# A change to a kernel

A Trainium2 kernel in Tile. Each change is traced through the code before it is run; then its result is given, and at the end why.

## The inputs

From the reference program:

~~~python
D_MODEL = 2048
BATCH = 1
SEQ = 256
DEPTH = 1
POOL_WINDOWS = (2, 4, 8, 16)
N_POOL_GROUPS = len(POOL_WINDOWS)
POOL_WIDTH = D_MODEL // 2
POOL_GROUP = POOL_WIDTH // N_POOL_GROUPS
HEAD_DIM = 128
ATTN_WIDTH = D_MODEL // 2
ATTN_HEADS = ATTN_WIDTH // HEAD_DIM
MOBA_BLOCK = 256
MOBA_TOPK = 3
Q_CHUNK = 64
IN_PROJ_WIDTH = POOL_WIDTH + 3 * ATTN_WIDTH + 2 * D_MODEL
N_GROUPS = 4
EXPERTS_PER_GROUP = 4
N_EXPERTS = N_GROUPS * EXPERTS_PER_GROUP
EXPERT_TOPK = 2
D_EXPERT = D_MODEL // 2
RMS_EPS = 1e-6
NEG_INF = -1e30
kernel_name = "hybrid_pool_moba_hmoe_block"
_drawn_inputs = setup_inputs
def setup_inputs(seed: int = 0) -> dict:
    key = jax.random.key(seed)
    ks = jax.random.split(key, 18)
    f32 = jnp.float32
    L = DEPTH
    def nrm(k, shape, scale):
        return jax.random.normal(k, shape, f32) * scale
    return {
        "x": nrm(ks[0], (BATCH, SEQ, D_MODEL), 1.0),
        "norm_mix": 1.0 + nrm(ks[1], (L, D_MODEL), 0.02),
        "w_in": nrm(ks[2], (L, D_MODEL, IN_PROJ_WIDTH), D_MODEL ** -0.5),
        "w_pool": nrm(ks[3], (L, N_POOL_GROUPS, POOL_GROUP, POOL_GROUP), POOL_GROUP ** -0.5),
        "pool_scale": 1.0 + nrm(ks[4], (L, POOL_WIDTH), 0.02),
        "w_branch_pool": nrm(ks[5], (L, POOL_WIDTH, D_MODEL), POOL_WIDTH ** -0.5),
        "w_branch_attn": nrm(ks[6], (L, ATTN_WIDTH, D_MODEL), ATTN_WIDTH ** -0.5),
        "w_out": nrm(ks[7], (L, D_MODEL, D_MODEL), D_MODEL ** -0.5),
        "norm_ffn": 1.0 + nrm(ks[8], (L, D_MODEL), 0.02),
        "w_r_group": nrm(ks[9], (L, D_MODEL, N_GROUPS), D_MODEL ** -0.5),
        "b_r_group": nrm(ks[10], (L, N_GROUPS), 0.01),
        "w_r_expert": nrm(ks[11], (L, N_GROUPS, D_MODEL, EXPERTS_PER_GROUP), D_MODEL ** -0.5),
        "b_r_expert": nrm(ks[12], (L, N_GROUPS, EXPERTS_PER_GROUP), 0.01),
        "w_gate": nrm(ks[13], (L, N_EXPERTS, D_MODEL, D_EXPERT), D_MODEL ** -0.5),
        "w_up": nrm(ks[14], (L, N_EXPERTS, D_MODEL, D_EXPERT), D_MODEL ** -0.5),
        "w_down": nrm(ks[15], (L, N_EXPERTS, D_EXPERT, D_MODEL), D_EXPERT ** -0.5),
        "norm_final": 1.0 + nrm(ks[16], (D_MODEL,), 0.02),
    }
def setup_inputs(seed=0):
    import zlib
    import numpy as np
    out = dict(_drawn_inputs(seed))
    spreads = {}
    factors = {'norm_mix': 4.903,
     'pool_scale': 2.81,
     'norm_ffn': 7.661,
     'b_r_group': 27.344,
     'b_r_expert': 22.725,
     'norm_final': 24.525}
    for name, (base, spread) in spreads.items():
        noise = np.random.default_rng([zlib.crc32(name.encode()), seed]).standard_normal(out[name].shape)
        drawn = base * np.exp(spread * noise) if base else spread * noise
        out[name] = __import__('jax').numpy.asarray(drawn.astype(out[name].dtype))
    for name, factor in factors.items():
        out[name] = (out[name] * factor).astype(out[name].dtype)
    return out
~~~

## The kernel

This version passes the check below.

~~~python
import math
from contextlib import ExitStack
import numpy as np
import concourse.bass as bass
import concourse.tile as tile
from concourse import mybir
from concourse._compat import with_exitstack
from concourse.bass import ds
F32 = mybir.dt.float32
F32R = mybir.dt.float32r
I32 = mybir.dt.int32
U32 = mybir.dt.uint32
BF16 = mybir.dt.bfloat16
AF = mybir.ActivationFunctionType
ALU = mybir.AluOpType
AX = mybir.AxisListType
PSUM = bass.MemoryType.PSUM
P = 128
D = 2048
S = 256
NT = S // P
KD = D // P
PW = 1024
HD = 128
NH = 8
NE = 16
NG = 4
DE = 1024
WINDOWS = (2, 4, 8, 16)
EPS = 1e-6
CAP = 64
NP = NE // 2
BIG = 1e30
KC = 4
CH = KC * 512
NRAW, NXW, NLW = 4, 11, 4
RW = 32
NBUSY = 40
NWARM = 16
@with_exitstack
def block_kernel(ctx, tc, A):
    nc = tc.nc
    out = A["out"]
    pe, act, dve, pool, sp = nc.tensor, nc.scalar, nc.vector, nc.gpsimd, nc.sync
    const = ctx.enter_context(tc.tile_pool(name="const", bufs=1))
    acc = const.tile([P, NT, D], F32, name="acc")
    ident = const.tile([P, P], F32, name="ident")
    tri = const.tile([P, 2, P], BF16, name="tri")
    iota = const.tile([P, CAP + 1], F32, name="iota")
    sel4 = const.tile([P, RW], F32, name="sel4")
    gmix = const.tile([P, KD], F32, name="gmix")
    gffn = const.tile([P, KD], F32, name="gffn")
    pscale = const.tile([P, 8], F32, name="pscale")
    br = const.tile([P, RW], F32, name="br")
    st = const.tile([P, 64], F32, name="st")
    halfc = const.tile([P, 2], F32, name="halfc")
    posm = const.tile([P, NT, NE], F32, name="posm")
    W = const.tile([P, NT, NE], F32, name="W")
    ovf = const.tile([P, 1], I32, name="ovf")
    wraw = ctx.enter_context(tc.tile_pool(name="wraw", bufs=NRAW))
    ps = ctx.enter_context(tc.tile_pool(name="ps", bufs=2, space=PSUM))
    def pmm(shape=(P, 512), **k):
        return ps.tile(list(shape), F32, name="mm", bufs=4, **k)
    def ptp(shape=(P, 512)):
        return ps.tile(list(shape), F32, name="tp", bufs=2)
    def psc(shape=(P, 512)):
        return ps.tile(list(shape), F32, name="sc", bufs=2)
    act.dma_start(out=gmix, in_=A["norm_mix"])
    pool.memset(halfc, -0.5)
    def sum_eps(ssq, v):
        dve.tensor_reduce(v, ssq, AX.X, ALU.add)
        dve.tensor_scalar(v, v, 1.0 / D, EPS, ALU.mult, ALU.add)
    def rms(part, v0, rstd, k):
        v, y, z = (st[:, c + k:c + k + 1] for c in (40, 42, 44))
        pool.tensor_scalar(v, part, 1.0 / D, v0, ALU.mult, ALU.add)
        pool.tensor_tensor(y, v, halfc[:, 0:1], ALU.pow)
        pool.tensor_tensor(z, y, y, ALU.mult)
        pool.tensor_tensor(z, z, v, ALU.mult)
        pool.tensor_scalar(z, z, -0.5, 1.5, ALU.mult, ALU.add)
        pool.tensor_tensor(rstd, y, z, ALU.mult)
    dense = ctx.enter_context(ExitStack())
    d8 = [dense.enter_context(tc.tile_pool(name=f"d8{i}", bufs=1, side="right")) for i in range(4)]
    dw, dn = (dense.enter_context(tc.tile_pool(name=n, bufs=2, side="right")) for n in ("dw", "dn"))
    astack = ExitStack()
    atp = astack.enter_context(tc.tile_pool(name="atp", bufs=2, side="right"))
    xstack = ExitStack()
    xp = xstack.enter_context(tc.tile_pool(name="xp", bufs=1))
    xh = xp.tile([P, KD, S], F32R, name="xh")
    xl = xp.tile([P, KD, S], F32R, name="xl")
    dist = atp.tile([P, 384], F32, name="dist", bufs=1)
    warm = atp.tile([P, 256], BF16, name="warm", bufs=1)
    dve.memset(warm, 1.0)
    wps = psc((P, 256))
    for _ in range(NWARM):
        pe.matmul(wps, warm[:, 0:P], warm, start=True, stop=True)
    wr = dn.tile([P, KD, RW], F32, name="wr", bufs=1)
    def act8(i, name, dtype, shape):
        return d8[i].tile(list(shape), dtype, name=name, tag="act8", bufs=1)
    def t2(name, shape=(P, 512), dtype=F32):
        return dn.tile(list(shape), dtype, name=name, tag="t2", bufs=4)
    def split_raw(src, parts):
        raw = wraw.tile([P, CH], F32, name="raw")
        n = CH // parts
        for i in range(parts):
            c = slice(i * n, (i + 1) * n)
            sp.dma_start(out=raw[:, c], in_=src[:, c])
        res = []
        for h in range(2):
            wh = dw.tile([P, CH // 2], F32R, name="wh", bufs=2)
            wl = dw.tile([P, CH // 2], F32R, name="wl", bufs=2)
            m = min(n, CH // 2)
            for i in range(CH // 2 // m):
                c = slice(i * m, (i + 1) * m)
                o = slice(h * CH // 2 + i * m, h * CH // 2 + (i + 1) * m)
                act.copy(wh[:, c], raw[:, o])
                dve.tensor_tensor(wl[:, c], raw[:, o], wh[:, c].bitcast(F32), ALU.subtract)
            res.append((wh.rearrange("p (k n) -> p k n", n=512), wl.rearrange("p (k n) -> p k n", n=512)))
        return res
    def project(src, nchunk, stat, before=None, loaded=None, parts=1, after=None):
        res = [pmm() for _ in range(NT)]
        K = nchunk * KC
        for c in range(nchunk):
            if before is not None:
                before(c)
            halves = split_raw(src[c], parts)
            if loaded is not None:
                loaded(c)
            def high(ki, t):
                k = c * KC + ki
                w = halves[ki // 2][0][:, ki % 2]
                pe.matmul(res[t], stat(0, k, t), w, start=(k == 0), stop=False)
                pe.matmul(res[t], stat(1, k, t), w, start=False, stop=False)
            def low(ki, t):
                k = c * KC + ki
                pe.matmul(res[t], stat(0, k, t), halves[ki // 2][1][:, ki % 2], start=False, stop=(k == K - 1))
            if after is not None and c == nchunk - 1:
                for t in range(NT):
                    for h in range(2):
                        for f in (high, low):
                            for ki in range(2):
                                f(2 * h + ki, t)
                    after(res, t)
            else:
                for h in range(2):
                    for f in (high, low):
                        for ki in range(2):
                            for t in range(NT):
                                f(2 * h + ki, t)
        return res
    rstd = st[:, 2:4]
    xt = [act8(1 + i, f"xt{i}", F32, (P, 8, S)) for i in range(2)]
    def turned(k):
        return xt[k // 8][:, k % 8]
    def load_xt(c, eng, n):
        for i in range(n):
            k = slice(4 * c % 8 + 4 // n * i, 4 * c % 8 + 4 // n * (i + 1))
            eng.dma_start(out=xt[c // 2][:, k], in_=A["x_t"][c, :, 4 // n * i:4 // n * (i + 1)])
    def split_x(c):
        for k in range(4 * c, 4 * c + 4):
            act.activation(xh[:, k], turned(k), AF.Copy, scale=gmix[:, k:k + 1])
            dve.scalar_tensor_tensor(xl[:, k], turned(k), gmix[:, k:k + 1], xh[:, k].bitcast(F32),
                                     op0=ALU.mult, op1=ALU.subtract)
    def x_first(c):
        if c == 0:
            load_xt(0, act, 2)
            split_x(0)
    def x_next(c):
        if c + 1 < 4:
            load_xt(c + 1, sp, 1)
            split_x(c + 1)
        if c in (1, 2):
            for t in range(NT):
                h = slice((c - 1) * 1024, c * 1024)
                sp.dma_start(out=acc[:, t, h], in_=A["x"][t, :, h])
    def row_norm():
        for t in range(NT):
            for c in range(4):
                junk = t2("junk")
                act.activation(junk, acc[:, t, c * 512:(c + 1) * 512], AF.Square,
                               accum_out=st[:, 8 + 4 * t + c:9 + 4 * t + c])
            sum_eps(st[:, 8 + 4 * t:11 + 4 * t], st[:, 48 + t:49 + t])
            rms(st[:, 11 + 4 * t:12 + 4 * t], st[:, 48 + t:49 + t], rstd[:, t:t + 1], t)
    def xstat(part, k, t):
        return (xl if part else xh)[:, k, t * P:(t + 1) * P]
    win = A["w_in"]
    def in_block(nb, **kw):
        return project([win[nb, c] for c in range(4)], 4, xstat, **kw)
    band = wraw.tile([P, 4, 384], F32, name="raw")
    wpool = wraw.tile([P, 4, 2, 256], F32, name="raw")
    u = act8(0, "u", F32, (P, NT, PW))
    for b in range(2):
        r = in_block(b, before=x_first, loaded=x_next, parts=4) if b == 0 else in_block(b)
        if b == 0:
            row_norm()
        for t in range(NT):
            act.activation(u[:, t, b * 512:(b + 1) * 512], r[t], AF.Copy, scale=rstd[:, t:t + 1])
        if b == 0:
            sp.dma_start(out=wpool, in_=A["w_pool"])
            sp.dma_start(out=band, in_=A["c_band"])
            sp.dma_start(out=ident, in_=A["c_ident"])
            pool.dma_start(out=pscale, in_=A["pool_scale"])
            pool.dma_start(out=dist, in_=A["c_dist"])
            pool.dma_start(out=iota, in_=A["c_iota"])
            trif = t2("trif", (P, 2, P))
            pool.dma_start(out=trif, in_=A["c_tri"])
            pool.tensor_copy(tri, trif)
            pool.dma_start(out=sel4, in_=A["c_sel"])
            pool.dma_start(out=gffn, in_=A["norm_ffn"])
            pool.dma_start(out=wr, in_=A["w_r"])
            pool.dma_start(out=br, in_=A["b_r"].partition_broadcast(P))
    yph = xp.tile([P, 8, S], F32R, name="yph")
    ypl = xp.tile([P, 8, S], F32R, name="ypl")
    for g in range(4):
        mx = t2("mx", (P, 2, S))
        for j in range(2):
            c = 2 * g + j
            pm = psc((P, S))
            pe.matmul(pm, u[:, 0, c * P:(c + 1) * P], band[:, g, 0:256], start=True, stop=False)
            pe.matmul(pm[:, P:S], u[:, 1, c * P:(c + 1) * P], band[:, g, 256:384], start=False, stop=True)
            act.copy(mx[:, j], pm)
        for j in range(2):
            c = 2 * g + j
            pm = psc((P, S))
            for kk in range(2):
                pe.matmul(pm, wpool[:, g, kk, j * P:(j + 1) * P], mx[:, kk], start=(kk == 0), stop=(kk == 1))
            act.activation(yph[:, c], pm, AF.Copy, scale=pscale[:, c:c + 1])
            dve.scalar_tensor_tensor(ypl[:, c], pm, pscale[:, c:c + 1], yph[:, c].bitcast(F32),
                                     op0=ALU.mult, op1=ALU.subtract)
    qT = act8(1, "qT", F32, (P, NH, S))
    kT = act8(2, "kT", F32, (P, NH, S))
    v = act8(3, "v", F32, (P, NT, PW))
    for dst, b0 in ((qT, 2), (kT, 4)):
        for b in range(2):
            r = in_block(b0 + b)
            for t in range(NT):
                tmp = t2("qk")
                act.activation(tmp, r[t], AF.Copy, scale=rstd[:, t:t + 1])
                tp = ptp((P, 4, P))
                for h in range(4):
                    pe.transpose(tp[:, h], tmp[:, h * P:(h + 1) * P], ident)
                dve.tensor_copy(dst[:, 4 * b:4 * b + 4, t * P:(t + 1) * P], tp)
    for b in range(2):
        r = in_block(6 + b)
        for t in range(NT):
            act.activation(v[:, t, b * 512:(b + 1) * 512], r[t], AF.Copy, scale=rstd[:, t:t + 1])
    oh = xp.tile([P, NH, S], F32R, name="oh")
    ol = xp.tile([P, NH, S], F32R, name="ol")
    scale = HD ** -0.5
    for h in range(NH):
        slope = 2.0 ** (-8.0 * (h + 1) / NH)
        sc = psc((P, 384))
        pe.matmul(sc[:, 0:P], qT[:, h, 0:P], kT[:, h, 0:P], start=True, stop=True)
        pe.matmul(sc[:, P:384], qT[:, h, P:S], kT[:, h, :], start=True, stop=True)
        a = atp.tile([P, 384], F32, name="att", bufs=3)
        dve.scalar_tensor_tensor(a, dist, -slope / scale, sc, op0=ALU.mult, op1=ALU.add)
        sm = atp.tile([P, 8], F32, name="sm", bufs=4)
        dve.tensor_reduce(sm[:, 0:1], a[:, 0:P], AX.X, ALU.max)
        dve.tensor_reduce(sm[:, 1:2], a[:, P:384], AX.X, ALU.max)
        dve.tensor_scalar(sm[:, 2:4], sm[:, 0:2], -scale, None, ALU.mult)
        act.activation(a[:, 0:P], a[:, 0:P], AF.Exp, bias=sm[:, 2:3], scale=scale, accum_out=sm[:, 4:5])
        act.activation(a[:, P:384], a[:, P:384], AF.Exp, bias=sm[:, 3:4], scale=scale, accum_out=sm[:, 5:6])
        dve.reciprocal(sm[:, 6:8], sm[:, 4:6])
        dve.tensor_scalar(a[:, 0:P], a[:, 0:P], sm[:, 6:7], None, ALU.mult)
        dve.tensor_scalar(a[:, P:384], a[:, P:384], sm[:, 7:8], None, ALU.mult)
        tp = ptp((P, 384))
        pe.transpose(tp[:, 0:P], a[:, 0:P], ident)
        pe.transpose(tp[:, P:S], a[:, P:S], ident)
        pe.transpose(tp[:, S:384], a[:, S:384], ident)
        pt = atp.tile([P, 384], F32, name="pt", bufs=2)
        act.copy(pt, tp)
        po = psc((P, S))
        pe.matmul(po, v[:, 0, h * HD:(h + 1) * HD], pt[:, 0:S], start=True, stop=False)
        pe.matmul(po[:, P:S], v[:, 1, h * HD:(h + 1) * HD], pt[:, S:384], start=False, stop=True)
        act.copy(oh[:, h], po)
        dve.tensor_tensor(ol[:, h], po, oh[:, h].bitcast(F32), ALU.subtract)
    astack.close()
    pool.tensor_tensor(wr, wr, gffn.unsqueeze(2).to_broadcast([P, KD, RW]), ALU.mult)
    mT = [act8(j, f"mT{j}", F32R, (P, 2, KC, S)) for j in range(4)]
    for j in range(4):
        gates = []
        for b0 in (8, 12):
            r = in_block(b0 + j)
            gs = []
            for t in range(NT):
                g_ = t2("gate")
                act.activation(g_, r[t], AF.Sigmoid, scale=rstd[:, t:t + 1])
                gs.append(g_)
            gates.append(gs)
        for bi, (wb, (hi, lo)) in enumerate(((A["w_bp"], (yph, ypl)), (A["w_ba"], (oh, ol)))):
            r = project([wb[j, c] for c in range(2)], 2,
                        lambda part, k, t: (lo if part else hi)[:, k, t * P:(t + 1) * P])
            for t in range(NT):
                dve.tensor_tensor(gates[bi][t], gates[bi][t], r[t], ALU.mult)
        for t in range(NT):
            dve.tensor_tensor(gates[0][t], gates[0][t], gates[1][t], ALU.add)
        for c in range(2):
            tp = ptp((P, 2, S))
            for i in range(2):
                for t in range(NT):
                    pe.transpose(tp[:, i, t * P:(t + 1) * P],
                                 gates[0][t][:, (2 * c + i) * P:(2 * c + i + 1) * P], ident)
            hi, lo = (mT[j][:, p_, 2 * c:2 * c + 2] for p_ in range(2))
            act.copy(hi, tp)
            dve.tensor_tensor(lo, tp, hi.bitcast(F32), ALU.subtract)
    xstack.close()
    moe = ctx.enter_context(ExitStack())
    w2p = moe.enter_context(tc.tile_pool(name="w2p", bufs=NXW, reuse_waits="tile"))
    W3 = [f"w3{i}" for i in range(NLW)]
    ring = ["w2"] * NXW + ["raw"] * NRAW
    pools = {"w2": w2p, "raw": wraw}
    names = iter(["w2"] * NXW + ["w4"] + ["raw"] + ["raw", "w30", "raw", "w31", "raw", "w32", "w33"] + ["w5"] * 2 + (ring + W3) * 40)
    def slot(names):
        nm = next(names)
        return pools[nm].tile([P, CH], F32, name=nm)
    def order(get):
        for fh in range(2):
            for m in ("w_gate", "w_up"):
                for c in range(4):
                    for e in range(2):
                        yield get(m, e, fh, c)
        for nb in range(4):
            for c in range(2):
                for e in range(2):
                    yield get("w_down", e, nb, c)
    class Stream:
        def __init__(self, srcs, names, halved=0):
            self.srcs, self.names, self.halved, self.ready, self.n = list(srcs), names, halved, [], 0
        def load(self, count, eng=sp):
            new = []
            for _ in range(count):
                new.append((slot(self.names), self.srcs[self.n]))
                self.n += 1
            n = 1 if self.n <= len(self.srcs) - self.halved else 2
            for h in range(n):
                c = slice(h * CH // n, (h + 1) * CH // n)
                for t_, src in new:
                    eng.dma_start(out=t_[:, c], in_=src[..., c])
            self.ready += [t_.rearrange("p (k n) -> p k n", k=KC) for t_, _ in new]
        def take(self, count):
            if len(self.ready) < count:
                self.load(count - len(self.ready))
            r, self.ready = self.ready[:count], self.ready[count:]
            return r
    main = Stream((s_ for p_ in range(NP) for s_ in order(lambda m, e, i, c: A[m][2 * p_ + e, i, c])), names, halved=2)
    r2 = st[:, 4:6]
    rt = moe.enter_context(tc.tile_pool(name="rt", bufs=1))
    L = rt.tile([P, NT, RW], F32, name="L")
    gm = rt.tile([P, NT, 8], F32, name="gm")
    gi = rt.tile([P, NT, 8], U32, name="gi")
    em = rt.tile([P, NT, NE], F32, name="em")
    e8 = rt.tile([P, NT, 8], F32, name="e8")
    ei = rt.tile([P, NT, 8], U32, name="ei")
    fi = rt.tile([P, NT, 4], F32, name="fi")
    sel = rt.tile([P, NT, 4], F32, name="sel")
    ex = rt.tile([P, NT, 4], F32, name="ex")
    sm = rt.tile([P, 8, NT], F32, name="rsm")
    M = rt.tile([P, NT, NE], BF16, name="M")
    lgs = dn.tile([P, NT, P], F32, name="lgs", bufs=1)
    def residual(res, t, nb):
        a = acc[:, t, nb * 512:(nb + 1) * 512]
        dve.tensor_tensor(a, a, res[t], ALU.add)
        junk = t2("junk")
        act.activation(junk, a, AF.Square, accum_out=st[:, 8 + 4 * t + nb:9 + 4 * t + nb])
        if nb == 2:
            sum_eps(st[:, 8 + 4 * t:11 + 4 * t], st[:, 48 + t:49 + t])
        if nb == 3:
            rms(st[:, 11 + 4 * t:12 + 4 * t], st[:, 48 + t:49 + t], r2[:, t:t + 1], t)
        tp = ptp((P, 4, P))
        x2 = t2("x2", (P, 4, P))
        for i in range(4):
            pe.transpose(tp[:, i], a[:, i * P:(i + 1) * P], ident)
        act.copy(x2[:, 0:2], tp[:, 0:2])
        (dve.tensor_copy if nb == 3 else act.copy)(x2[:, 2:4], tp[:, 2:4])
        lg = psc((P, P))
        for i in range(4):
            pe.matmul(lg[i * RW:(i + 1) * RW], wr[:, 4 * nb + i], x2[:, i], start=True, stop=True)
        if nb == 0:
            dve.tensor_copy(lgs[:, t], lg)
        else:
            dve.tensor_tensor(lgs[:, t], lgs[:, t], lg, ALU.add)
    def logits(t):
        lgp = ptp((P, RW))
        pe.matmul(lgp, lgs[:, t], sel4, start=True, stop=True)
        dve.scalar_tensor_tensor(L[:, t], lgp, r2[:, t:t + 1], br, op0=ALU.mult, op1=ALU.add)
    def route(t):
        dve.max(gm[:, t], L[:, t, 0:8])
        dve.max_index(gi[:, t], gm[:, t], L[:, t, 0:8])
        dve.tensor_copy(fi[:, t, 0:1], gi[:, t, 0:1])
        dve.tensor_scalar(sel[:, t], iota[:, 0:4], fi[:, t, 0:1], -BIG, ALU.not_equal, ALU.mult)
        dve.tensor_tensor(em[:, t].rearrange("p (g e) -> p g e", e=4),
                          L[:, t, 8:24].rearrange("p (g e) -> p g e", e=4),
                          sel[:, t].unsqueeze(2).to_broadcast([P, 4, 4]), ALU.add)
        dve.max(e8[:, t], em[:, t])
        dve.max_index(ei[:, t], e8[:, t], em[:, t])
        dve.tensor_copy(fi[:, t, 1:3], ei[:, t, 0:2])
        dve.tensor_scalar(M[:, t], iota[:, 0:NE], fi[:, t, 1:2], None, ALU.is_equal)
        dve.scalar_tensor_tensor(M[:, t], iota[:, 0:NE], fi[:, t, 2:3], M[:, t], op0=ALU.is_equal, op1=ALU.add)
    def place(t):
        pp = psc((P, 512))
        for i in range(t + 1):
            pe.matmul(pp[:, 0:NE], tri[:, 0 if i == t else 1], M[:, i], start=(i == 0), stop=(i == t))
        dve.tensor_tensor(posm[:, t], pp[:, 0:NE], M[:, t], ALU.mult)
    w4stack = ExitStack()
    pools["w4"] = w4stack.enter_context(tc.tile_pool(name="w4", bufs=1, reuse_waits="tile"))
    busy = rt.tile([P, 256], BF16, name="busy")
    spare = []
    for nb in range(4):
        def before(c, nb=nb):
            if 0 <= 4 * nb + c - 4 < NXW + 1:
                main.load(1)
        def after(res, t):
            residual(res, t, 3)
            logits(t)
            if t == 0:
                act.copy(busy, acc[:, 0, 3 * 512:3 * 512 + 256])
                spare.append(res[0])
        r = project([A["w_out"][nb, c] for c in range(4)], 4,
                    lambda part, k, t: mT[k // KC][:, part, k % KC, t * P:(t + 1) * P],
                    before=before, after=after if nb == 3 else None)
        if nb < 3:
            for t in range(NT):
                residual(r, t, nb)
    for f in (route, place):
        for t in range(NT):
            f(t)
    dense.close()
    for i in range(NLW):
        pools[f"w3{i}"] = moe.enter_context(tc.tile_pool(name=f"w3{i}", bufs=1, side="right", reuse_waits="tile"))
    for e in (sp, sp, sp, sp, sp, sp, sp, sp):
        main.load(1, e)
    mp = moe.enter_context(tc.tile_pool(name="mp", bufs=2, side="right", reuse_waits="tile"))
    w5stack = ExitStack()
    pools["w5"] = w5stack.enter_context(tc.tile_pool(name="w5", bufs=2, side="right", reuse_waits="tile"))
    main.load(2)
    def combine():
        dve.tensor_scalar(sm[:, 0], gm[:, :, 0], -1.0, None, ALU.mult)
        dve.tensor_tensor(sm[:, 2], e8[:, :, 1], e8[:, :, 0], ALU.subtract)
        for t in range(NT):
            act.activation(ex[:, t], L[:, t, 0:4], AF.Exp, bias=sm[:, 0, t:t + 1], accum_out=sm[:, 1, t:t + 1])
        act.activation(sm[:, 3], sm[:, 2], AF.Exp)
        dve.scalar_tensor_tensor(sm[:, 4], sm[:, 3], 1.0, sm[:, 1], op0=ALU.add, op1=ALU.mult)
        dve.reciprocal(sm[:, 5], sm[:, 4])
        dve.tensor_tensor(sm[:, 6], sm[:, 5], sm[:, 3], ALU.mult)
        for t in range(NT):
            dve.tensor_scalar(W[:, t], iota[:, 0:NE], fi[:, t, 1:2], sm[:, 5, t:t + 1], ALU.is_equal, ALU.mult)
            dve.tensor_scalar(em[:, t], iota[:, 0:NE], fi[:, t, 2:3], sm[:, 6, t:t + 1], ALU.is_equal, ALU.mult)
        dve.tensor_tensor(W, W, em, ALU.add)
        cnt = ptp((P, 512))
        for t in range(NT):
            pe.matmul(cnt[:, 0:NE], tri[:, 1], M[:, t], start=(t == 0), stop=(t == NT - 1))
        dve.tensor_reduce(sm[:, 7, 0:1], cnt[:, 0:NE], AX.X, ALU.max)
        dve.tensor_copy(ovf, sm[:, 7, 0:1])
    mp2 = None
    h2 = []
    def keep():
        w5stack.close()
        p_ = moe.enter_context(tc.tile_pool(name="h2p", bufs=1, side="right", reuse_waits="tile"))
        for t in range(NT):
            h2.append(p_.tile([P, D], F32, name=f"h2{t}"))
            for c in range(2):
                act.activation(h2[t][:, c * 1024:(c + 1) * 1024], acc[:, t, c * 1024:(c + 1) * 1024], AF.Copy,
                               scale=r2[:, t:t + 1])
    def experts(stream, pcol, wcols, base, first=False, done=None, ends=None):
        nonlocal mp2
        G = mp.tile([P, NT, P], F32, name="G", bufs=1)
        for t in range(NT):
            pc = pcol(t)
            if base:
                pcb = mp.tile([P, 2], F32, name="pcb", bufs=2)
                dve.tensor_scalar(pcb, pc, -float(base), None, ALU.add)
                pc = pcb
            dve.tensor_tensor(G[:, t].rearrange("p (e s) -> p e s", e=2),
                              iota[:, 1:].unsqueeze(1).to_broadcast([P, 2, CAP]),
                              pc.unsqueeze(2).to_broadcast([P, 2, CAP]), ALU.is_equal)
        xg = mp.tile([P, KD, P], F32, name="xg", bufs=1)
        Gs = G
        if first:
            Gs = mp.tile([P, NT, P], F32, name="scat", bufs=1)
            for t in range(NT):
                dve.tensor_scalar(Gs[:, t], G[:, t], r2[:, t:t + 1], None, ALU.mult)
        def tokens(t, k):
            return acc[:, t, k * P:(k + 1) * P] if first else h2[t][:, k * P:(k + 1) * P]
        def gather(g):
            tp = ptp((P, 2, P))
            for t in range(NT):
                for i in range(2):
                    k = 2 * g + i
                    pe.matmul(tp[:, i], tokens(t, k), Gs[:, t], start=(t == 0 and i == 0),
                              stop=(t == NT - 1 and i == 1))
            dve.tensor_tensor(xg[:, 2 * g:2 * g + 2], tp,
                              gffn[:, 2 * g:2 * g + 2].unsqueeze(2).to_broadcast([P, 2, P]), ALU.mult)
        def mac(dst, lhs, k0, first, last, meanwhile=None):
            ws = stream.take(2)
            for ki in range(KC):
                if meanwhile is not None and ki % 2 == 0:
                    meanwhile((k0 + ki) // 2)
                for e in range(2):
                    pe.matmul(dst[e * CAP:(e + 1) * CAP], lhs[:, k0 + ki, e * CAP:(e + 1) * CAP], ws[e][:, ki],
                              start=(first and ki == 0), stop=(last and ki == KC - 1))
        def gather_next(g):
            for n in ((1,), (), (2, 3), (4,), (5,), (6,), (7,), ())[g]:
                gather(n)
        gather(0)
        for fh in range(2):
            pa, pu = pmm(), pmm()
            for dst in (pa, pu):
                for c in range(4):
                    mac(dst, xg, 4 * c, c == 0, c == 3, gather_next if fh == 0 and dst is pa else None)
                    if first and fh == 0 and dst is pa and c == 0:
                        for _ in range(NBUSY):
                            pe.matmul(spare[0][:, 0:256], tri[:, 0], busy, start=True, stop=True)
                if fh == 0 and dst is pa:
                    if first:
                        combine()
                    sct = ptp((P, 512))
                    for t in range(NT):
                        pe.transpose(sct[:, t * P:(t + 1) * P], G[:, t], ident)
                    sc = mp.tile([P, NT, P], F32R, name="scat", bufs=1)
                    act.copy(sc, sct[:, 0:S].rearrange("p (t n) -> p t n", t=NT))
                    wp_ = ptp((P, 512))
                    for t in range(NT):
                        pe.matmul(wp_[:, 0:2], G[:, t], wcols(t), start=(t == 0), stop=(t == NT - 1))
                    wsl = mp.tile([P, 1], F32, name="wsl")
                    act.copy(wsl[0:CAP], wp_[0:CAP, 0:1])
                    act.copy(wsl[CAP:P], wp_[CAP:P, 1:2])
                if fh == 1 and dst is pa and first:
                    keep()
            if mp2 is None:
                w4stack.close()
                mp2 = moe.enter_context(tc.tile_pool(name="mp2", bufs=1, reuse_waits="tile"))
            if fh == 0:
                hT = mp2.tile([P, 8, P], F32, name="hT")
            sg = mp2.tile([P, 512], F32, name="sg")
            act.activation(sg, pa, AF.Sigmoid)
            dve.tensor_tensor(sg, sg, pa, ALU.mult)
            dve.tensor_tensor(sg, sg, pu, ALU.mult)
            tp = ptp((P, 4, P))
            for i in range(4):
                pe.transpose(tp[:, i], sg[:, i * P:(i + 1) * P], ident)
            act.copy(hT[:, 4 * fh:4 * fh + 4], tp)
        for nb in range(4):
            if ends is not None and nb == 0:
                for t in range(NT):
                    ends.append(pmm())
                    pe.matmul(ends[t], ident, acc[:, t, 1536:], start=True, stop=False)
            py = pmm()
            end = ends is not None and nb == 3
            for c in range(2):
                mac(py, hT, 4 * c, c == 0, c == 1)
            if end:
                yh, yl = (mp2.tile([P, 512], F32R, name="y", bufs=2) for _ in range(2))
                act.activation(yh, py, AF.Copy, scale=wsl[:, 0:1])
                dve.scalar_tensor_tensor(yl, py, wsl[:, 0:1], yh.bitcast(F32), op0=ALU.mult, op1=ALU.subtract)
                for y in (yh, yl):
                    for t in range(NT):
                        pe.matmul(ends[t], sc[:, t], y, start=False, stop=(y is yl))
                for t in range(NT):
                    done(t, nb, ends[t])
                return
            y = mp2.tile([P, 512], F32, name="y", bufs=2)
            act.activation(y, py, AF.Copy, scale=wsl[:, 0:1])
            for t in range(NT):
                pt = psc()
                pe.matmul(pt, sc[:, t].bitcast(F32), y, start=True, stop=True)
                a = acc[:, t, nb * 512:(nb + 1) * 512]
                dve.tensor_tensor(a, a, pt, ALU.add)
                if done is not None:
                    done(t, nb, a)
    def pair(p_, **kw):
        experts(main, lambda t: posm[:, t, 2 * p_:2 * p_ + 2], lambda t: W[:, t, 2 * p_:2 * p_ + 2],
                0, p_ == 0, **kw)
    def last(t, nb, a):
        junk = mp2.tile([P, 512], F32, name="sg")
        act.activation(junk, a, AF.Square, accum_out=st[:, 20 + 4 * t + nb:21 + 4 * t + nb])
        if nb == 2:
            sum_eps(st[:, 20 + 4 * t:23 + 4 * t], st[:, 50 + t:51 + t])
    def finish(gfin, names, ends):
        r3 = st[:, 6:8]
        for t in range(NT):
            rms(st[:, 23 + 4 * t:24 + 4 * t], st[:, 50 + t:51 + t], r3[:, t:t + 1], t)
        o = [slot(names) for _ in range(NT)]
        for t in range(NT):
            for c0, c1 in (((0, 512), (512, 1024)) if t == 0 else ((0, 1024),)) + ((1024, 2048),):
                parts = [(c0, c1, acc[:, t, c0:c1])] if c1 < D else [
                    (c0, 1536, acc[:, t, c0:1536]), (1536, D, ends[t])]
                for d0, d1, src in parts:
                    dve.scalar_tensor_tensor(o[t][:, d0:d1], src, r3[:, t:t + 1], gfin[:, d0:d1],
                                             op0=ALU.mult, op1=ALU.mult)
                sp.dma_start(out=out[t, :, c0:c1], in_=o[t][:, c0:c1])
    for p_ in range(NP - 1):
        pair(p_)
    ends = []
    pair(NP - 1, done=last, ends=ends)
    rest = iter(ring)
    gfin = slot(rest)
    sp.dma_start(out=gfin, in_=A["norm_final"].partition_broadcast(P))
    finish(gfin, rest, ends)
    for t in range(NT):
        dve.tensor_copy(acc[:, t, 1536:], ends[t])
    nmax = nc.values_load(ovf[0:1, 0:1], min_val=0, max_val=S)
    with tc.If(nmax > CAP):
        with tc.For_i(0, NP, 1) as i:
            pc2 = mp.tile([P, NT, 2], F32, name="pc2", bufs=1)
            wc2 = mp.tile([P, NT, 2], F32, name="wc2", bufs=1)
            for t in range(NT):
                dve.tensor_copy(pc2[:, t], posm[:, t, ds(i * 2, 2)])
                dve.tensor_copy(wc2[:, t], W[:, t, ds(i * 2, 2)])
            for base in range(CAP, S, CAP):
                srcs = order(lambda m, e, a, c: A[m][ds(i * 2 + e, 1), a, c])
                experts(Stream(srcs, iter(W3 * 12)), lambda t: pc2[:, t], lambda t: wc2[:, t], base)
        for nb in range(4):
            for t in range(NT):
                last(t, nb, acc[:, t, nb * 512:(nb + 1) * 512])
        finish(gfin, iter(W3), [acc[:, t, 1536:] for t in range(NT)])
    moe.close()
def _constants():
    c = {}
    c["c_ident"] = np.eye(P, dtype=np.float32)
    tri = np.zeros((P, 2, P), np.float32)
    tri[:, 0] = np.triu(np.ones((P, P), np.float32))
    tri[:, 1] = 1.0
    c["c_tri"] = tri
    c["c_iota"] = np.tile(np.arange(CAP + 1, dtype=np.float32), (P, 1))
    c["c_sel"] = np.tile(np.eye(RW, dtype=np.float32), (P // RW, 1))
    t = np.arange(S)
    d = (t[:, None] - t[None, :]).astype(np.float32)
    d[d < 0] = BIG
    c["c_dist"] = np.concatenate([d[:P, :P], d[P:, :]], axis=1)
    band = np.zeros((P, 4, 384), np.float32)
    for g, w in enumerate(WINDOWS):
        m = np.zeros((S, S), np.float32)
        for q in range(S):
            lo = max(0, q - w + 1)
            m[lo:q + 1, q] = np.float32(1.0) / np.float32(min(q + 1, w))
            m[q, q] -= np.float32(1.0)
        band[:, g, 0:256] = m[:P, :]
        band[:, g, 256:384] = m[P:, P:]
    c["c_band"] = band
    return c
def _layout(i):
    a = {k: np.asarray(v) for k, v in i.items()}
    o = {}
    def blocks(w, k, n):
        return np.ascontiguousarray(w.reshape(k // KC, KC, P, n, 512).transpose(3, 0, 2, 1, 4)).reshape(n, k // KC, P, CH)
    def eblocks(w, k, n):
        e = w.shape[0]
        return np.ascontiguousarray(w.reshape(e, k // KC, KC, P, n, 512).transpose(0, 4, 1, 3, 2, 5)).reshape(
            e, n, k // KC, P, CH)
    o["x"] = a["x"].reshape(NT, P, D)
    o["x_t"] = np.ascontiguousarray(o["x"].reshape(S, 4, 4, P).transpose(1, 3, 2, 0))
    o["w_in"] = blocks(a["w_in"][0], KD, 16)
    o["w_bp"] = blocks(a["w_branch_pool"][0], 8, 4)
    o["w_ba"] = blocks(a["w_branch_attn"][0], 8, 4)
    o["w_out"] = blocks(a["w_out"][0], KD, 4)
    o["w_gate"] = eblocks(a["w_gate"][0], KD, 2)
    o["w_up"] = eblocks(a["w_up"][0], KD, 2)
    o["w_down"] = eblocks(a["w_down"][0], 8, 4)
    o["w_pool"] = np.ascontiguousarray(a["w_pool"][0].reshape(4, 2, P, 256).transpose(2, 0, 1, 3))
    for n, src in (("norm_mix", "norm_mix"), ("norm_ffn", "norm_ffn"), ("pool_scale", "pool_scale")):
        o[n] = np.ascontiguousarray(a[src][0].reshape(-1, P).T)
    wr = np.zeros((D, RW), np.float32)
    wr[:, 0:4] = a["w_r_group"][0]
    wr[:, 8:24] = a["w_r_expert"][0].transpose(1, 0, 2).reshape(D, NE)
    o["w_r"] = np.ascontiguousarray(wr.reshape(KD, P, RW).transpose(1, 0, 2))
    br = np.zeros(RW, np.float32)
    br[0:4] = a["b_r_group"][0]
    br[4:8] = -3e38
    br[8:24] = a["b_r_expert"][0].reshape(NE)
    o["b_r"] = br
    o["norm_final"] = a["norm_final"]
    o.update(_constants())
    return {k: np.ascontiguousarray(v) for k, v in o.items()}
def kernel(**inputs):
    import concourse.bacc as bacc
    from concourse.bass_utils import run_bass_kernel_spmd
    arrays = _layout(inputs)
    nc = bacc.Bacc("TRN2", target_bir_lowering=False, num_devices=1)
    aps, feed = {}, {}
    for name, a in arrays.items():
        feed[f"in_{name}"] = a
        aps[name] = nc.dram_tensor(f"in_{name}", a.shape, mybir.dt.from_np(a.dtype), kind="ExternalInput").ap()
    aps["out"] = nc.dram_tensor("out_0", (NT, P, D), F32, kind="ExternalOutput").ap()
    with tile.TileContext(nc) as tc:
        block_kernel(tc, aps)
    r = run_bass_kernel_spmd(nc, [feed], core_ids=[0])
    return r.results[0]["out_0"].reshape(1, S, D)
~~~

## The check

Each version is built for the chip and then run in the instruction-level simulator with its race detector on. The run must end, and the outputs must be finite and agree with the reference within bounds. A version can fail by a data race, a semaphore race, a deadlock, NaN or inf, wrong values, a read of memory that it has not written, or a refusal by the build. The simulator fills memory that was never written with NaN and refuses most reads of bytes that still belong to an earlier tile. Tile gives a tile its slot at its first write; tiles of one tag take their slots in the order in which the code first writes them, while other ready work may be reordered; a deadlock over slots is found when the kernel is built.

## Change 1, to the kernel above

~~~diff
--- before.py
+++ after.py
@@ -538,6 +538,15 @@
             for i in range(4):
                 pe.transpose(tp[:, i], sg[:, i * P:(i + 1) * P], ident)
             act.copy(hT[:, 4 * fh:4 * fh + 4], tp)
+        held = []
+        def spread(y, nb):
+            for t in range(NT):
+                pt = psc()
+                pe.matmul(pt, sc[:, t].bitcast(F32), y, start=True, stop=True)
+                a = acc[:, t, nb * 512:(nb + 1) * 512]
+                dve.tensor_tensor(a, a, pt, ALU.add)
+                if done is not None:
+                    done(t, nb, a)
         for nb in range(4):
             if ends is not None and nb == 0:
                 for t in range(NT):
@@ -547,6 +556,8 @@
             end = ends is not None and nb == 3
             for c in range(2):
                 mac(py, hT, 4 * c, c == 0, c == 1)
+                if c == 0 and held:
+                    spread(*held.pop())
             if end:
                 yh, yl = (mp2.tile([P, 512], F32R, name="y", bufs=2) for _ in range(2))
                 act.activation(yh, py, AF.Copy, scale=wsl[:, 0:1])
@@ -559,46 +570,58 @@
                 return
             y = mp2.tile([P, 512], F32, name="y", bufs=2)
             act.activation(y, py, AF.Copy, scale=wsl[:, 0:1])
-            for t in range(NT):
-                pt = psc()
-                pe.matmul(pt, sc[:, t].bitcast(F32), y, start=True, stop=True)
-                a = acc[:, t, nb * 512:(nb + 1) * 512]
-                dve.tensor_tensor(a, a, pt, ALU.add)
-                if done is not None:
-                    done(t, nb, a)
+            if ends is None:
+                spread(y, nb)
+            else:
+                held.append((y, nb))
     def pair(p_, **kw):
         experts(main, lambda t: posm[:, t, 2 * p_:2 * p_ + 2], lambda t: W[:, t, 2 * p_:2 * p_ + 2],
                 0, p_ == 0, **kw)
+    r3 = st[:, 6:8]
+    part = [st[:, 20 + i:21 + i + 4 * (NT - 1):4] for i in range(4)]
     def last(t, nb, a):
         junk = mp2.tile([P, 512], F32, name="sg")
         act.activation(junk, a, AF.Square, accum_out=st[:, 20 + 4 * t + nb:21 + 4 * t + nb])
-        if nb == 2:
-            sum_eps(st[:, 20 + 4 * t:23 + 4 * t], st[:, 50 + t:51 + t])
-    def finish(gfin, names, ends):
-        r3 = st[:, 6:8]
-        for t in range(NT):
-            rms(st[:, 23 + 4 * t:24 + 4 * t], st[:, 50 + t:51 + t], r3[:, t:t + 1], t)
-        o = [slot(names) for _ in range(NT)]
-        for t in range(NT):
-            for c0, c1 in (((0, 512), (512, 1024)) if t == 0 else ((0, 1024),)) + ((1024, 2048),):
-                parts = [(c0, c1, acc[:, t, c0:c1])] if c1 < D else [
-                    (c0, 1536, acc[:, t, c0:1536]), (1536, D, ends[t])]
-                for d0, d1, src in parts:
-                    dve.scalar_tensor_tensor(o[t][:, d0:d1], src, r3[:, t:t + 1], gfin[:, d0:d1],
-                                             op0=ALU.mult, op1=ALU.mult)
-                sp.dma_start(out=out[t, :, c0:c1], in_=o[t][:, c0:c1])
+    def weigh(o, gfin, t, nb, a):
+        c = slice(nb * 512, (nb + 1) * 512)
+        dve.tensor_tensor(o[t][:, c], a, gfin[:, c], ALU.mult)
+    def sum3():
+        dve.tensor_tensor(st[:, 50:52], part[0], part[1], ALU.add)
+        dve.tensor_tensor(st[:, 50:52], st[:, 50:52], part[2], ALU.add)
+        dve.tensor_scalar(st[:, 50:52], st[:, 50:52], 1.0 / D, EPS, ALU.mult, ALU.add)
+    def finish(o):
+        v, y, z = (st[:, c:c + 2] for c in (40, 42, 44))
+        dve.scalar_tensor_tensor(v, part[3], 1.0 / D, st[:, 50:52], op0=ALU.mult, op1=ALU.add)
+        pool.tensor_tensor(y, v, halfc, ALU.pow)
+        dve.tensor_tensor(z, y, y, ALU.mult)
+        dve.scalar_tensor_tensor(z, z, -0.5, v, op0=ALU.mult, op1=ALU.mult)
+        dve.scalar_tensor_tensor(r3, z, 1.5, y, op0=ALU.add, op1=ALU.mult)
+        for t in range(NT):
+            for c0, c1 in ((0, 512), (512, 1024), (1024, 2048)) if t == 0 else ((0, 1024), (1024, 2048)):
+                a = o[t][:, c0:c1]
+                if t == 1 and c0 == 0:
+                    act.activation(a, a, AF.Copy, scale=r3[:, t:t + 1])
+                else:
+                    dve.tensor_scalar(a, a, r3[:, t:t + 1], None, ALU.mult)
+                sp.dma_start(out=out[t, :, c0:c1], in_=a)
     for p_ in range(NP - 1):
         pair(p_)
-    ends = []
-    pair(NP - 1, done=last, ends=ends)
-    rest = iter(ring)
-    gfin = slot(rest)
-    sp.dma_start(out=gfin, in_=A["norm_final"].partition_broadcast(P))
-    finish(gfin, rest, ends)
-    for t in range(NT):
-        dve.tensor_copy(acc[:, t, 1536:], ends[t])
+    ends, late = [], {}
+    def done(t, nb, a):
+        if not late:
+            gf = slot(names)
+            sp.dma_start(out=gf, in_=A["norm_final"].partition_broadcast(P))
+            late["g"], late["o"] = gf, [slot(names) for _ in range(NT)]
+        last(t, nb, a)
+        weigh(late["o"], late["g"], t, nb, a)
+        if nb == 2 and t == NT - 1:
+            sum3()
+    pair(NP - 1, done=done, ends=ends)
+    finish(late["o"])
     nmax = nc.values_load(ovf[0:1, 0:1], min_val=0, max_val=S)
     with tc.If(nmax > CAP):
+        for t in range(NT):
+            dve.tensor_copy(acc[:, t, 1536:], ends[t])
         with tc.For_i(0, NP, 1) as i:
             pc2 = mp.tile([P, NT, 2], F32, name="pc2", bufs=1)
             wc2 = mp.tile([P, NT, 2], F32, name="wc2", bufs=1)
@@ -608,10 +631,16 @@
             for base in range(CAP, S, CAP):
                 srcs = order(lambda m, e, a, c: A[m][ds(i * 2 + e, 1), a, c])
                 experts(Stream(srcs, iter(W3 * 12)), lambda t: pc2[:, t], lambda t: wc2[:, t], base)
+        rest = iter(W3)
+        gf, o = slot(rest), [slot(rest) for _ in range(NT)]
+        sp.dma_start(out=gf, in_=A["norm_final"].partition_broadcast(P))
         for nb in range(4):
             for t in range(NT):
-                last(t, nb, acc[:, t, nb * 512:(nb + 1) * 512])
-        finish(gfin, iter(W3), [acc[:, t, 1536:] for t in range(NT)])
+                a = acc[:, t, nb * 512:(nb + 1) * 512]
+                last(t, nb, a)
+                weigh(o, gf, t, nb, a)
+        sum3()
+        finish(o)
     moe.close()
 def _constants():
     c = {}
~~~

### Trace

1. Hunks in order.
- `spread` and `held`: the scatter matmul into a `psc` tile and the add into `acc` move into a helper.
- After `mac` with `c == 0`, a held `(y, nb)` is spread; touches tags `y` (bufs 2) and `sc` (bufs 2).
- With `ends is None` the spread is immediate; otherwise it is deferred.
- New `part`, `weigh`, `sum3`, `finish(o)`: `st` columns 20-27, 40-45, 50-51, 6-7; in-place scaling of `o`.
- `done` takes `gf` and two `o` tiles from `names` in the middle of the last pair.
- The copy of `ends` into `acc` moves inside `tc.If`; tag `mm` (bufs 4).
- The `If` tail takes `gf` and `o` from `W3`.

2. Deferred spread in the last pair. nb=0: `y0` is written and held. nb=1: after c=0, spread(y0,0); `y1` takes the second `y` slot. nb=2: spread(y1,1); `y2` needs the slot of `y0`, whose reader is already issued. nb=3: spread(y2,2) after c=0; `yh` takes the slot of `y1`, `yl` that of `y2`, both readers earlier in the code. All three blocks are spread, and block 3 goes through `ends`. The seed reads `acc[:, t, 1536:]`, which the spreads of nb 0-2 do not write. Pairs 0-6 keep the old order.

3. Which names do `gf` and `o` draw? The stream has 8 pairs × (32 + 16) = 384 loads. The prefix of `names` has 11+1+1+7+2 = 22 entries, then a cycle of 19: positions 0-10 `w2`, 11-14 `raw`, 15-18 `w30`..`w33`. Preloads are 12 + 8 + 2 = 22; after they are used, `take` loads two at a time. The first `done` comes at nb=1 after c=0. Consumed by then: 336 + 32 + 4 + 2 = 374. Then (374−22) mod 19 = 352 − 342 = 10. So `gf` is `w2` (10), `o[0]` is `raw` (11), `o[1]` is `raw` (12).

4. The ten remaining loads take positions 13-18, then 0-3: `raw`, `raw`, `w30`..`w33`, four `w2`. Does any wait for a long-held slot? `raw` has four slots: `o[0]`, `o[1]` and two weights fill them exactly, each replacing a tile of the previous cycle consumed about 19 loads earlier. `w2` has 11 slots; `gf` holds one and four further tiles need four others, held by weights consumed before `gf` was drawn. No request needs `gf` or `o` released.

5. First-write order in tag `raw`. The code writes `o[0]` (`weigh`, t=0), `o[1]` (t=1), then the two weight DMAs for nb=1, c=1. Those DMAs are therefore placed behind DVE work that needs the spread matmul, the add and `gf`. All of these come earlier in the code and none needs the later weights, so the chain is a delay, not a cycle. The `halved` test counts `self.n`, which the extra `slot` calls leave alone.

6. Statistics. `part[i] = st[:, 20+i:25+i:4]` gives columns (20,24), (21,25), (22,26), (23,27). `last` writes column 20+4t+nb, so `part[nb][t]` matches. The largest stop is 28, inside 64. `sum3` runs at nb=2, t=1, after `last` of that call, so columns 20-22 and 24-26 are all written. Columns 23 and 27 come from `done(t, 3, ends[t])` before `finish`.

7. Arithmetic. `st[50:52] = (p0+p1+p2)/D + EPS`; `v = p3/D + that`. `y = v^-0.5` with `halfc`, whose two columns `pool.memset(halfc, -0.5)` sets. `z = (y²·−0.5)·v`; `r3 = (z+1.5)·y`, the same Newton step as `rms`. Columns 40:42, 42:44 and 44:46 are disjoint. Output is `(a·gf)·r3`, only a reordering of the product. `weigh` covers all four 512-blocks for both t before the scaling reads them, and the scaling ranges cover 0-2048.

8. Legality. The GpSimd `pow` has SBUF operands only, [P,2] each. `weigh` at nb=3 has one PSUM input; the Trainium skill, PSUM — Partial Sum Buffer, allows VectorE one tensor input from PSUM. All operands start at partition 0. The strided `part` views are element-aligned fp32. The ACT Copy in place uses an fp32 pointer scale.

9. Bank collision on `ends[t]`. `last` reads it on ACT and `weigh` reads it on DVE, back to back. The same skill page states that two engines reading one bank and quadrant collide. Both accesses are to one tile, and Tile serializes a same-bank pair of two engines within a tensor, which orders them. In the old code the DVE read sat behind `r3`; that data wait is gone and the bank tracking replaces it.

10. Is `ends` safe across the `If`? Its last read is now inside the block, so its two `mm` slots may be held until the copies, or until the whole block ends. In the first case the loop has four slots. In the second it has two. Demand in the loop: `pa, pu` take two; the next `pa, pu` are written after the `sg` ops have read the first pair; `py` tiles follow one at a time; no `ends` are made there. Two slots suffice, and none of these waits on a later instruction. How the builder places the release of an outer tile read inside a block is not in the printed lines. The copies precede the `For_i` in the code and its writes to `acc` depend on them.

11. Does the branch run? 512 assignments over 16 experts average 32. With `norm_ffn` at 7.661 the logit spread is near 7.7 against biases near 0.27, so counts should stay well under 64 and the branch is likely skipped. Nothing after the `If` reads `acc[:, t, 1536:]`.

12. If it runs: `gf`, `o[0]`, `o[1]` are `w30`, `w31`, `w32`, each bufs 1, written after the loop. The main stream's tiles there were consumed at nb=2. `sp.dma_start(out=gf, ...)` precedes `weigh` in the code. `sum3` follows all `last` calls and overwrites 50:52. The second writes to `out` follow the first on tracked tensors. No pool grows, so no space sum is needed.

13. Weighing. No certain fault was found. The riskiest new access is the DVE copy of the PSUM tiles `ends[t]` inside `tc.If`; two free `mm` slots serve the loop, closed by `pa, pu = pmm(), pmm()` being the peak demand. Next is the full `raw` ring, closed by the count in step 4. A slot deadlock at build is the remaining possibility; the forecast is a pass.

Verdict before the run: it passes the check (chance of passing: 77 in 100).

### Result

The version deadlocked.

~~~text
DeadlockException: Deadlock detected!
Tile mm_7744 (needed by I-7712, BassTileLoopBlock from kernel.py::625) is waiting for a slot of tag 'mm' (without tag= or offset=, a tile's tag is its name) of pool 'ps' (bufs=4); only 2 of that tag's slots are held (by mm_7511, mm_7513), but this control-flow block can't start until as many are free as its body uses.
If the tiles on a line above must be live at the same time, raise bufs= for their tag or give some of them another tag.
  line 712, in kernel: with tile.TileContext(nc) as tc:
~~~

## Trying a fix

The message says that mm_7744, needed by the loop block, waits for tag 'mm' of pool 'ps', `bufs=4`, while mm_7511 and mm_7513 hold two slots. These two are likely `ends[0]` and `ends[1]`, the `pmm()` tiles that outlive the last pair. The change put `dve.tensor_copy(acc[:, t, 1536:], ends[t])` inside `tc.If`, so their last use belongs to that block and the slots stay held across the `For_i`. Each `experts` call in the loop makes four gate and up tiles and four `py` tiles, so its body uses all four slots. Step 10 counted a peak of two live tiles, but the block must have its slots free before it starts. A repair must end the use of `ends` before the block. A higher `bufs` would not fit: `mm`, `tp` and `sc` already fill eight banks. No other outer tile read inside shares a rotating tag with the loop.

~~~diff
--- before.py
+++ after.py
@@ -619,8 +619,8 @@
     pair(NP - 1, done=done, ends=ends)
     finish(late["o"])
+    for t in range(NT):
+        dve.tensor_copy(acc[:, t, 1536:], ends[t])
     nmax = nc.values_load(ovf[0:1, 0:1], min_val=0, max_val=S)
     with tc.If(nmax > CAP):
-        for t in range(NT):
-            dve.tensor_copy(acc[:, t, 1536:], ends[t])
         with tc.For_i(0, NP, 1) as i:
             pc2 = mp.tile([P, NT, 2], F32, name="pc2", bufs=1)
~~~

With the copies before `tc.If`, both `ends` tiles are released before the block, and all four `mm` slots can be free for the loop, as in the passing kernel. The copies write only `acc[:, t, 1536:]`, which `finish` no longer reads. The remaining risk is a fault the deadlock hid: the tail's three `W3` tiles, the deferred spreads or the new statistics. Each `W3` slot is free after the loop, so a pass is likely. Chance of passing: 88 in 100.

The patched version passed the check.

The run confirms that ending the `ends` reads ahead of `tc.If` cures the fault, and the check met no second one. The result does not show whether the run entered the branch, so it need not have exercised the tail inside `tc.If`; the patched version was not run on a chip. It gives up the skipped copies: they execute even when the branch is not taken. "A repair must end the use of `ends` before the block" is too strong: the message also allows another tag, such as `mm` at `bufs=2` beside a new tag of two, untested.

## Why change 1 failed

The deciding rule comes from the message: a control-flow block "can't start until as many are free as its body uses". Before the change, the copies of `ends` into `acc` stood ahead of `nc.values_load` and the `If` tail read `acc`, so no `mm` tile from outside was in use when the branch began. The change moved the copies into `tc.If`, and the two `ends` tiles then still held two of the four `mm` slots when the loop block needed them. The refusal comes at build, whichever way `nmax` falls.

On a chip. The build stops while the instructions are being ordered, so no program exists and nothing reaches a chip.

The trace in hindsight. Step 10 reached the right tiles and the right case, slots held until "the whole block ends", then closed it with "Two slots suffice, and none of these waits on a later instruction." It counted the peak of live tiles, which is two, and assumed without checking that a dynamic loop takes slots one tile at a time like unrolled code. The message's rule is a reservation at entry to the block. The printed code showed the exposure: 24 `pmm()` tiles, eight for each of the bases 64, 128 and 192, rotate through `bufs=4` in the `tc.For_i` body. Step 13 repeated the false closure, "two free `mm` slots serve the loop". Step 11, "the branch is likely skipped", has no bearing, since slots for the branch are allocated at build. The counts of steps 3, 4 and 6 (384, 22, 374, position 10, stop 28) recount correctly, and those lines stand in the patched version.

To carry over. When a change moves the last read of an outer tile inside `tc.If`, treat its slot as held while a `tc.For_i` in that block starts. Compare the free slots of that tag with the slots the loop body rotates through, not with the peak number of live tiles.
